# A change to a kernel

A Trainium2 kernel in raw Bass. Each change is traced through the code before it is run; then its result is given, and at the end why.

## The inputs

From the reference program:

~~~python
D_MODEL = 1024
BATCH = 1
SEQ = 512
DEPTH = 1
GLA_HEADS = 4
GLA_KEY_DIM = D_MODEL // 2
GLA_VALUE_DIM = D_MODEL
GLA_HEAD_K = GLA_KEY_DIM // GLA_HEADS
GLA_HEAD_V = GLA_VALUE_DIM // GLA_HEADS
GATE_RANK = 16
GATE_NORMALIZER = 16.0
CHUNK = 64
POOL_GROUPS = 4
POOL_WIDTH = D_MODEL // 2
POOL_GROUP_W = POOL_WIDTH // POOL_GROUPS
POOL_OUT_GROUP_W = D_MODEL // POOL_GROUPS
POOL_WINDOWS = (2, 4, 8, 16)
N_BRANCHES = 2
D_FF = -(-8 * D_MODEL // (3 * 256)) * 256
IN_WIDTH = 2 * GLA_KEY_DIM + 2 * GLA_VALUE_DIM + 2 * GATE_RANK + POOL_WIDTH + N_BRANCHES * D_MODEL
EPS = 1e-6
ATTN_HEADS = 8
ATTN_HEAD_DIM = 64
ATTN_WIDTH = ATTN_HEADS * ATTN_HEAD_DIM
DILATED_PATTERNS = ((128, 1), (512, 4), (2048, 16))
ATTN_BLOCK = 128
N_BUCKETS = 32
MAX_DISTANCE = 2048
NEG_INF = -1e30
HGRN_HEADS = 8
HGRN_KEY_DIM = 128
HGRN_VAL_DIM = 128
HGRN_FDIM = HGRN_HEADS * HGRN_KEY_DIM
HGRN_WIDTH = HGRN_HEADS * HGRN_VAL_DIM
HGRN_CHUNK = 64
_drawn_inputs = setup_inputs
def setup_inputs(seed=0):
    out = dict(first_inputs(seed))
    for name, value in second_inputs(seed + 1).items():
        if name != "x":
            out[name + "_2"] = value
    return out
def setup_inputs(seed=0):
    import zlib
    import numpy as np
    out = dict(_drawn_inputs(seed))
    spreads = {}
    factors = {'b_decay_fwd': 5.754,
     'b_decay_bwd': 5.541,
     'gla_norm': 3.584,
     'b_ada_2': 3.353,
     'norm_g_2': 2.896,
     'hgrn_onorm_g_2': 4.064,
     'hgrn_lb_2': 5.58}
    for name, (base, spread) in spreads.items():
        noise = np.random.default_rng([zlib.crc32(name.encode()), seed]).standard_normal(out[name].shape)
        drawn = base * np.exp(spread * noise) if base else spread * noise
        out[name] = __import__('jax').numpy.asarray(drawn.astype(out[name].dtype))
    for name, factor in factors.items():
        out[name] = (out[name] * factor).astype(out[name].dtype)
    return out
~~~

## The kernel

This version passes the check below. Parts that the changes do not touch are left out, as marked.

~~~python
import concourse.bass as bass
from concourse import mybir
from contextlib import ExitStack
import math
import numpy as np
P = 128
DM = 1024
L = 512
KT = DM // P
TT = L // P
GLA_HEADS, DK, DV, CHUNK = 4, 128, 256, 64
NCH = L // CHUNK
RANK = 16
LR = 2 * RANK
# ... lines 15 to 17 left out
D_FF = 2816
FT = D_FF // P
# ... lines 20 to 42 left out
U_LR, U_HEAD, U_C, U_POOL, U_BR, U_OUT = 0, 1, 17, 23, 24, 28
U_FIN, U_FOUT, U_ATT, U_HG, U_G2 = 32, 54, 70, 78, 94
U_BA, U_BB, U_OUT2, U_END = 102, 104, 108, 112
def first_tile(u):
    if u == 0:
        return 0
    if u <= U_POOL:
        return 2 * u - 1
    if u <= U_FOUT:
        return 53 + 2 * (u - U_BR)
    if u <= U_ATT:
        return 113 + (u - U_FOUT)
    if u <= U_BA:
        return 129 + 2 * (u - U_ATT)
    if u == U_BA + 1:
        return 197
    return 201 + 2 * (u - U_BB)
def shape_constants():
    f = np.float32
    ident = np.eye(P, dtype=f)
# ... lines 63 to 94 left out
def build(nc, inp, out):
# ... lines 96 to 102 left out
    raw = at("raw", 0, [P, 2, 16 * P])
    whi = at("whi", 16, [P, 2, 16 * P], f32r)
    wlo = at("wlo", 32, [P, 2, 16 * P], f32r)
    hhi = at("hhi", 48, [P, KT, L], f32r)
    hlo = at("hlo", 64, [P, KT, L], f32r)
# ... lines 108 to 110 left out
    ident = at("ident", S0, [P, P])
# ... lines 112 to 114 left out
    vcol = at("vcol", S0 + 1, [P, P])
# ... lines 116 to 138 left out
    vrow = at("vrow", A0 + 32, [P, P])
# ... lines 140 to 149 left out
    wlr = at("wlr", A0 + 58, [P, KT, LR])
# ... lines 151 to 216 left out
    with ctx:
        acc = [ctx.enter_context(nc.psum_tensor(f"acc{b}", [P, L], f32)) for b in range(4)]
        M = [ctx.enter_context(nc.psum_tensor(f"mid{b}", [P, L], f32)) for b in range(4)]
# ... lines 220 to 223 left out
        s_unit_in = [sem(f"unit_in{b}") for b in range(2)]
# ... lines 225 to 227 left out
        s_acc_full = sem("acc_full")
# ... lines 229 to 313 left out
        s_lr_in = sem("lr_in")
# ... lines 315 to 327 left out
        s_norm_lo = sem("norm_lo")
# ... lines 329 to 346 left out
        s_rows_in = sem("rows_in")
        s_col_mm = sem("col_mm")
        s_cols = sem("cols")
# ... lines 350 to 352 left out
        s_unit_hi = sem("unit_hi")
        s_unit_lo = sem("unit_lo")
# ... lines 355 to 370 left out
        def later(n):
            return not isinstance(n, int) or n > 0
        def x_rms_done(t):
            return (3, 5, 8, 10)[t]
        def nth(n):
            return n * KT
# ... lines 377 to 383 stand in the diff
            return M[d][:, n * DV:(n + 1) * DV] if n < 2 else M[2][:, d * DV:(d + 1) * DV]
        def cols(t, k):
            return t[:, ds(k, 1), :].rearrange("p a n -> p (a n)") if not isinstance(k, int) else t[:, k, :]
# ... lines 387 to 390 left out
        def used_before(u, lin=None):
            if isinstance(u, int) and lin is None:
                return first_tile(u - 1) if u >= 2 else 0
            return lin
        def split_hi(act, u, slot, n=16 * P, lin=None, head=False):
            act.wait_ge(s_unit_in[slot], (head_count if head else unit_count)(u, slot))
            if later(used_before(u, lin)):
                act.wait_ge(s_acc_full, used_before(u, lin))
            nc.scalar.activation(whi[:, slot, 0:n], raw[:, slot, 0:n], ACT.Copy).then_inc(s_unit_hi, 1)
        def split_lo(pool, u, slot, n=16 * P):
            pool.wait_ge(s_unit_hi, u + 1)
            nc.gpsimd.tensor_tensor(wlo[:, slot, 0:n], raw[:, slot, 0:n], whi[:, slot, 0:n].bitcast(f32),
                                    ALU.subtract).then_inc(s_unit_lo, 1)
        def unit_count(u, slot):
            if isinstance(u, int):
                return 32 * ((u + 1) // 2) if u < U_POOL else 32 * (u // 2)
            return (u - slot) * 16
# ... lines 408 to 414 stand in the diff
                h = whi[:, slot, k * ncol + j * P:k * ncol + (j + 1) * P]
                lo = wlo[:, slot, k * ncol + j * P:k * ncol + (j + 1) * P]
                nc.tensor.matmul(acc[bank][:, :], h, xh[:, k, :], start=(k == 0), stop=False)
                nc.tensor.matmul(acc[bank][:, :], h, xl[:, k, :], start=False, stop=False)
                last = nc.tensor.matmul(acc[bank][:, :], lo, xh[:, k, :], start=False, stop=(k == nk - 1))
            last.then_inc(s_acc_full, 1)
        def pe_part(bank, slot, j, k0, k1):
            for k in range(k0, k1):
                ws = slice(k * 2 * P + j * P, k * 2 * P + (j + 1) * P)
                nc.tensor.matmul(acc[bank][:, :], whi[:, slot, ws], hhi[:, k, :], start=(k == 0), stop=False)
                nc.tensor.matmul(acc[bank][:, :], whi[:, slot, ws], hlo[:, k, :], start=False, stop=False)
                last = nc.tensor.matmul(acc[bank][:, :], wlo[:, slot, ws], hhi[:, k, :], start=False,
                                        stop=(k == KT - 1))
            if k1 == KT:
                last.then_inc(s_acc_full, 1)
        def pe_values(bank, slot, pair, xh, xl):
            for t in (2 * pair, 2 * pair + 1):
                o = acc[bank][:, (t % 2) * DV:(t % 2 + 1) * DV]
                for k in range(KT):
                    h, lo = whi[:, slot, k * DV:(k + 1) * DV], wlo[:, slot, k * DV:(k + 1) * DV]
# ... lines 435 to 438 left out
            last.then_inc(s_acc_full, 1)
        def kview(w, c0, n):
            return w.rearrange("(k p) n -> p k n", p=P)[:, :, ds(c0, n)]
        def rawk(slot, nk, ncol, j0=0, n=None):
            return raw[:, slot, 0:nk * ncol].rearrange("p (k n) -> p k n", k=nk)[:, :, j0:j0 + (n or ncol)]
        def TL(u0, c, per=0, i=0):
            t = first_tile(u0) + c
            if isinstance(i, int):
                t += per * i
                return t % 4, t + 1, t // 4
            return t % 4, t + 1 + i * per, t // 4 + i * (per // 4)
# ... lines 450 to 461 left out
        def row_load(eng, name, r):
# ... lines 463 to 465 left out
            eng.dma_start(vrow[r:r + v.shape[0], :], v).then_inc(s_rows_in, 16)
        block = ctx.enter_context(nc.Block())
        @block.sync
        def _(sp):
            def load(u, slot, src, nk=KT, ncol=2 * P):
                raw_free(sp, u)
                sp.dma_start(rawk(slot, nk, ncol), src).then_inc(s_unit_in[slot], 32)
            def load_pair(u, slot, w, ca, cb):
                raw_free(sp, u)
                sp.dma_start(rawk(slot, KT, 2 * P, 0, P), kview(w, ca, P)).then_inc(s_unit_in[slot], 16)
                sp.dma_start(rawk(slot, KT, 2 * P, P, P), kview(w, cb, P)).then_inc(s_unit_in[slot], 16)
            xn = inp["x"][0].rearrange("(t p) d -> t p d", p=P)
            sp.dma_start(ident[:, :], inp["ident"]).then_inc(s_first_in, 16)
            for t in range(TT):
                sp.dma_start(xnat[:, t, :], xn[t]).then_inc(s_x_in[t], 16)
            sp.dma_start(wlr[:, :, :], kview(w_in, C_LR, LR)).then_inc(s_lr_in, 16)
            sp.dma_start(lr_sum[:, :], inp["strip_sum"]).then_inc(s_lr_in, 16)
# ... lines 483 to 520 left out
            def ffn_out_load(i, j):
# ... lines 522 to 524 left out
                sp.dma_start(rawk(j % 2, half, P), kview(src, i * 256 + (j // 2) * P, P))\
                    .then_inc(s_unit_in[j % 2], 32)
# ... lines 527 to 542 left out
            sp.wait_ge(s_acc_full, first_tile(U_ATT))
# ... lines 544 to 558 left out
            for wide, row in ((alpha_row, alpha_dram), (gain_row, inp["final_g_2"])):
                sp.dma_start(wide[:, :], bass.AP(tensor=row.tensor, offset=0, ap=[[0, P], [1, DM]]))\
                    .then_inc(s_rows_in, 16)
# ... lines 562 to 571 left out
        def _(act):
# ... lines 573 to 586 left out
            def norm_hi(n):
                for k in range(KT):
                    act.wait_ge(s_norm_ht, nth(n - 1) + k + 1)
                    A(hhi[:, k, :], nht[:, k % 2, :], ACT.Identity, bias=mod[:, k:k + 1]).then_inc(s_norm_hi, 1)
            nc.scalar.preload_act_table_set(LN_EXP)
            act.wait_ge(s_consts, 1)
            for t in range(TT):
# ... lines 594 to 603 left out
                if t == 0:
                    act.wait_ge(s_col_mm, 1)
                    A(vcol[:, R_NM:R_NM + KT], M[0][:, 0:KT], ACT.Copy).then_inc(s_cols, 1)
            act.wait_ge(s_cols, 1)
            for k in range(KT):
# ... lines 609 to 624 stand in the diff
            def head_evict_qk(h):
                for c, dst, sc in ((0, gq, DK ** -0.5), (1, gk, 1.0)):
                    b, full, _ = TL(U_HEAD, c, 8, h)
                    act.wait_ge(s_acc_full, full)
                    if later(h):
                        act.wait_ge(s_der, h * 6)
                    A(dst[:, :], acc[b][:, :], ACT.Copy, scale=sc).then_inc(s_acc_free[b], 1)
            for i in range(8):
                if i == 4:
                    head_evict_qk(0)
                    split_hi(act, 3, 0)
                if i == 7:
                    split_hi(act, 4, 1)
# ... lines 638 to 641 left out
                A(t, M[i % 4][:, :], ACT.Abs, bias=vcol[:, R_BF + i:R_BF + i + 1]).then_inc(s_la_abs, 1)
# ... lines 643 to 650 left out
            A(small[:, 24:32], vcol[:, R_C:R_C + KT], ACT.Sigmoid).then_inc(s_csig, 1)
            def head_evict_ga(h):
                for c in range(2):
                    b, full, _ = TL(U_HEAD, 2 + c, 8, h)
                    act.wait_ge(s_acc_full, full)
                    A(cols(sig_ga, h * 2 + c), acc[b][:, :], ACT.Sigmoid).then_inc(s_acc_free[b], 1)
            def head_evict_v(h):
                for c in range(2):
                    b, full, _ = TL(U_HEAD, 4 + c, 8, h)
                    act.wait_ge(s_acc_full, full)
# ... lines 661 to 663 left out
            def head_evict_r(h):
                for c in range(2):
                    b, full, _ = TL(U_HEAD, 6 + c, 8, h)
                    act.wait_ge(s_acc_full, full)
# ... lines 668 to 684 left out
            def gla_kdT(g):
                for d in range(2):
                    act.wait_ge(s_kd_tr, g * 2 + d + 1)
                    A(kdT[:, d, :, :].rearrange("p t k -> p (t k)"), M[d][:, :], ACT.Copy).then_inc(s_kdT, 1)
# ... lines 689 to 721 left out
            for j in range(2):
                split_hi(act, U_C + j + 1, (j + 1) % 2)
                for c in range(2):
                    b, full, _ = TL(U_C, 2 * j + c)
                    act.wait_ge(s_acc_full, full)
                    act.wait_ge(s_upad_zero, 1)
                    A(upad[:, 2 * j + c, PAD:PAD + L], acc[b][:, :], ACT.Copy).then_inc(s_acc_free[b], 1)
                if j == 0:
                    gla_kdT(g)
            for j in range(4):
                if j < 3:
                    split_hi(act, U_C + 3 + j, (3 + j) % 2)
                else:
                    act.wait_ge(s_pw_in, 16)
                    act.wait_ge(s_b_ready, 8)
                    A(pwhi[:, :], pwraw[:, :], ACT.Copy).then_inc(s_unit_hi, 1)
# ... lines 738 to 742 left out
                if j == 2:
                    for m in range(NG):
                        act.wait_ge(s_gfin, 2 * GLA_HEADS + 1)
                        act.wait_ge(s_pooled, m + 1)
                        A(phi[:, m, :], upad[:, m, PAD:PAD + L], ACT.Copy).then_inc(s_p_hi, 1)
                    for k in range(KT):
                        A(ohi[:, k, :], o_all[:, k, :], ACT.Copy).then_inc(s_o_hi, 1)
                for c in range(2):
                    b, full, _ = TL(U_C, 4 + 2 * j + c)
                    act.wait_ge(s_acc_full, full)
                    act.wait_ge(s_der, 6 * GLA_HEADS)
                    A(gbm[:, 2 * j + c, :], acc[b][:, :], ACT.Sigmoid).then_inc(s_acc_free[b], 1)
            for j in range(4):
                split_hi(act, U_BR + j + 1, (j + 1) % 2, lin=first_tile(U_POOL) if j == 0 else None)
                for c in range(2):
                    k = 2 * j + c
                    act.wait_ge(s_merged, k + 1)
                    A(mhi[:, k, :], sig_ga[:, k, :], ACT.Copy).then_inc(s_merge_hi, 1)
            act.wait_ge(s_merge_lo, KT)
            for j in range(4):
                for k in (2 * j, 2 * j + 1):
                    act.wait_ge(s_x_tr, KT + k + 1)
                    A(xres[:, k, :], M[k % 4][:, :], ACT.Copy).then_inc(s_x_res, 1)
# ... lines 766 to 889 left out
            def hg_evict_f(h):
                b, full, _ = TL(U_HG, 1, 4, h)
                act.wait_ge(s_acc_full, full)
# ... lines 893 to 895 left out
            def hg_evict_q(h):
                b, full, _ = TL(U_HG, 0, 4, h)
                act.wait_ge(s_acc_full, full)
# ... lines 899 to 903 left out
            def hg_evict_i(g):
                b, full, _ = TL(U_HG, 2, 4, g)
                act.wait_ge(s_acc_full, full)
                if not later(g):
                    act.wait_ge(s_av_tr, A_HEADS // 2)
                A(hi_[:, :], acc[b][:, :], ACT.Copy).then_inc(s_acc_free[b], 1)
            def hg_evict_z(g):
                b, full, _ = TL(U_HG, 3, 4, g)
                act.wait_ge(s_acc_full, full)
# ... lines 913 to 942 left out
            def hg_copies(g):
                act.wait_ge(s_h_itr, g + 1)
                A(hit[:, :, :].rearrange("p t v -> p (t v)"), M[0][:, :], ACT.Copy).then_inc(s_h_cp, 1)
                act.wait_ge(s_h_ktr, g + 1)
                A(hkT[:, :, :].rearrange("p t k -> p (t k)"), M[1][:, :], ACT.Copy).then_inc(s_h_cp, 1)
# ... lines 948 to 962 left out
            def gate_evict(k):
                b, full, _ = TL(U_G2, k)
                act.wait_ge(s_acc_full, full)
# ... lines 966 to 990 left out
            for j in range(2, 8):
# ... lines 992 to 996 left out
                if j == 5:
                    act.wait_ge(s_h_out, H_HEADS + 1)
                    for k in range(AW // P):
                        A(oahi[:, k, :], oa[:, k, :], ACT.Copy).then_inc(s_oa_hi, 1)
            for k in range(KT):
                A(hhi[:, k, :], ob[:, k, :], ACT.Copy).then_inc(s_ob_hi, 1)
            for u in range(U_BA, U_OUT2):
                split_hi(act, u + 1, (u + 1) % 2)
                if u > U_BB:
                    act.wait_ge(s_ob_lo, KT)
                    for k in (2 * (u - U_BB - 1), 2 * (u - U_BB - 1) + 1):
                        act.wait_ge(s_x_tr, 2 * KT + k + 1)
                        A(xmn[:, :, k * P:(k + 1) * P], M[k % 4][:, :].rearrange("p (t c) -> p t c", c=P), ACT.Copy)\
                            .then_inc(s_xm_nat, 1)
                if u >= U_BB:
                    for c in range(2):
                        k = 2 * (u - U_BB) + c
                        act.wait_ge(s_merge2, k + 1)
                        A(nhi[:, k, :], sgb[:, k, :], ACT.Copy).then_inc(s_n_hi, 1)
            split_hi(act, U_OUT2 + 1, 1)
            for k in (KT - 2, KT - 1):
                act.wait_ge(s_x_tr, 2 * KT + k + 1)
                A(xmn[:, :, k * P:(k + 1) * P], M[k % 4][:, :].rearrange("p (t c) -> p t c", c=P), ACT.Copy)\
                    .then_inc(s_xm_nat, 1)
# ... lines 1021 to 1027 stand in the diff
                    act.wait_ge(s_z_sq, h * TT + t)
# ... lines 1029 to 1034 stand in the diff
                act.wait_ge(s_z_sq, TT + t + 1)
                act.wait_ge(s_norm_rs, 3)
                A(xrs[:, t:t + 1], aden[:, 1, t:t + 1], ACT.Ln, bias=xss[:, t:t + 1], scale=1.0 / DM)\
                    .then_inc(s_ln, 1)
# ... lines 1039 to 1041 left out
                act.wait_ge(s_y_nat, t + 1)
                A(ynat[:, t, 0:L], ynat[:, t, 0:L], ACT.Copy, scale=xrs[:, t:t + 1]).then_inc(s_y_act, 1)
        @block.vector
        def _(dve):
# ... lines 1046 to 1055 stand in the diff
            V.memset(eps_col[:, :], EPS).then_inc(s_consts, 1)
            V.memset(eps2_col[:, :], EPS * EPS).then_inc(s_consts, 1)
            V.memset(gfac[:, :, :, :], 1.0).then_inc(s_consts, 1)
            V.memset(one_col[:, :], 1.0).then_inc(s_consts, 1)
# ... lines 1060 to 1073 left out
            def norm_split(n, g, rs=nrs, shift=False):
                def low(k):
                    dve.wait_ge(s_norm_hi, nth(n + 1) + k + 1)
                    h = hhi[:, k, :].bitcast(f32)
                    if shift:
                        V.scalar_tensor_tensor(hlo[:, k, :], nht[:, k % 2, :], mod[:, k:k + 1], h, ALU.add,
                                               ALU.subtract).then_inc(s_norm_lo, 1)
                    else:
                        V.tensor_tensor(hlo[:, k, :], nht[:, k % 2, :], h, ALU.subtract).then_inc(s_norm_lo, 1)
                for k in range(KT):
                    if k > 1:
                        dve.wait_ge(s_norm_lo, nth(n + 1) + k - 1)
# ... lines 1086 to 1105 left out
            dve.wait_ge(s_cols, 1)
            for k in range(KT):
                dve.wait_ge(s_norm_hi, k + 1)
                V.scalar_tensor_tensor(hlo[:, k, :], x_bank(k)[:, :], vcol[:, R_NM + k:R_NM + k + 1],
                                       hhi[:, k, :].bitcast(f32), ALU.mult, ALU.subtract).then_inc(s_norm_lo, 1)
# ... lines 1111 to 1113 left out
            dve.wait_ge(s_cols, 2)
            for i in range(8):
# ... lines 1116 to 1121 left out
                V.tensor_tensor(m[:, :], m[:, :], lt[:, i % 2, :], ALU.subtract).then_inc(s_la, 1)
# ... lines 1123 to 1126 left out
            dve.wait_ge(s_cols, 2)
# ... lines 1128 to 1130 left out
            V.tensor_tensor(lbt[:, 3, :], lb0, lbt[:, 2, :], ALU.subtract).then_inc(s_lb, 1)
            V.tensor_tensor(lbt[:, 4, :], lb1, lbt[:, 2, :], ALU.subtract).then_inc(s_lb, 1)
            dve.wait_ge(s_csig, 1)
            V.tensor_tensor(silu_c, vcol[:, R_C:R_C + KT], small[:, 24:32], ALU.mult).then_inc(s_silu_c, 1)
# ... lines 1135 to 1143 left out
            def gla_derive(h):
                dve.wait_ge(*moved(U_HEAD, 0, 8, h))
                dve.wait_ge(*moved(U_HEAD, 1, 8, h))
# ... lines 1147 to 1229 left out
            for m, w in enumerate(POOL_WINDOWS):
# ... lines 1231 to 1254 left out
                V.scalar_tensor_tensor(u[:, PAD:L - PAD], sums[:, PAD:L - PAD], 1.0 / w, u[:, PAD:L - PAD],
                                       ALU.mult, ALU.subtract).then_inc(s_pool_mid, 1)
                dve.wait_ge(s_pool_edge, 2 * m + 2)
                for side, c0 in ((0, 0), (1, L - PAD)):
                    V.tensor_tensor(u[:, c0:c0 + PAD], edges[:, side * PAD:(side + 1) * PAD], u[:, c0:c0 + PAD],
                                    ALU.subtract).then_inc(s_pool_side if side == 0 else s_pooled, 1)
# ... lines 1261 to 1273 left out
            for k in range(KT):
                b, full, free = TL(U_POOL, k)
                dve.wait_ge(s_acc_full, full)
# ... lines 1277 to 1279 left out
            for k in range(KT):
                b, full, free = TL(U_BR, k)
                dve.wait_ge(s_acc_full, full)
# ... lines 1283 to 1287 left out
                V.tensor_tensor(mlo[:, k, :], sig_ga[:, k, :], mhi[:, k, :].bitcast(f32), ALU.subtract)\
                    .then_inc(s_merge_lo, 1)
            norm_zero(0)
            for k in range(KT):
                b, full, free = TL(U_OUT, k)
                dve.wait_ge(s_acc_full, full)
# ... lines 1294 to 1297 left out
                V.scalar_tensor_tensor(hlo[:, k, :], xres[:, k, :], vcol[:, R_NF + k:R_NF + k + 1],
                                       hhi[:, k, :].bitcast(f32), ALU.mult, ALU.subtract).then_inc(s_norm_lo, 1)
            def ada_tile(n, slot):
# ... lines 1301 to 1304 left out
                dve.wait_ge(s_ada_step, n * 3 + 1)
                V.tensor_tensor(w[:, 0:4, :], w[:, 0:4, :], w[:, 4:8, :], ALU.add).then_inc(s_ada_step, 1)
                dve.wait_ge(s_ada_step, n * 3 + 2)
                V.tensor_tensor(w[:, 0:2, :], w[:, 0:2, :], w[:, 2:4, :], ALU.add).then_inc(s_ada_step, 1)
# ... lines 1309 to 1315 stand in the diff
                    bu, full, ufree = TL(U_FIN, 2 * j + 1, 4, i)
                    dve.wait_ge(s_norm_rs, 1)
                    dve.wait_ge(s_acc_full, gfull)
                    V.tensor_tensor(fsg[:, j, :], acc[bg][:, :], nrs[:, :], ALU.mult).then_inc(s_f_norm, 1)
# ... lines 1320 to 1322 left out
                    dve.wait_ge(s_acc_full, full)
                    dve.wait_ge(s_acc_free[bg], gfree + 1)
                    V.tensor_tensor(faa[:, j, :], fsg[:, j, :], acc[bu][:, :], ALU.mult)\
                        .then_inc(s_acc_free[bu], 1)
# ... lines 1327 to 1332 stand in the diff
            V.memset(faa[:, 1, :], 0.0).then_inc(s_mid_acc, 1)
            dve.wait_ge(s_norm_zero, 2)
            def ffn_out(i, last=False):
                for j in range(4):
                    b, full, free = TL(U_FOUT, j, 4, i)
                    dve.wait_ge(s_acc_full, full)
# ... lines 1339 to 1341 left out
                    if later(i * 4 + j):
# ... lines 1343 to 1360 left out
            dve.wait_ge(s_f_norm, FT + 1)
            ffn_out(0)
            dve.wait_ge(s_ada_used, FT + 2)
            V.tensor_tensor(mod[:, :], M[2][:, 0:24], vcol[:, R_ADA:R_ADA + 24], ALU.add).then_inc(s_mod, 1)
# ... lines 1365 to 1368 left out
            V.tensor_tensor(mid_col, g2_col, vcol[:, R_NFIN:R_NFIN + KT], ALU.mult).then_inc(s_mod, 1)
# ... lines 1370 to 1379 left out
            dve.wait_ge(s_unit_hi, U_ATT + 2)
            dve.wait_ge(s_unit_lo, U_ATT + 1)
            V.tensor_tensor(wlo[:, 1, :], raw[:, 1, :], whi[:, 1, :].bitcast(f32), ALU.subtract).then_inc(s_unit_lo, 1)
# ... lines 1383 to 1439 left out
            def hg_factors(g):
# ... lines 1441 to 1450 left out
                V.tensor_tensor(hkd[:, :].rearrange("p (n c) -> p n c", c=P),
                                b[:, :, P - 1:P].to_broadcast([P, TT, P]), b, ALU.subtract).then_inc(s_h_df, 1)
                for lev in range(LEVELS):
# ... lines 1454 to 1459 left out
                    V.tensor_tensor(ww[:, :, half:], bb[:, :, half:], mid, ALU.subtract).then_inc(s_h_df, 1)
# ... lines 1461 to 1544 left out
            for k in range(KT):
                b, full, _ = TL(U_BA, k)
                dve.wait_ge(s_acc_full, full)
                dve.wait_ge(*moved(U_G2, k))
                V.tensor_tensor(sga[:, k, :], sga[:, k, :], acc[b][:, :], ALU.mult).then_inc(s_acc_free[b], 1)
            for k in range(KT):
                b, full, free = TL(U_BB, k)
                dve.wait_ge(s_acc_full, full)
# ... lines 1553 to 1558 left out
                V.tensor_tensor(nlo[:, k, :], sgb[:, k, :], nhi[:, k, :].bitcast(f32), ALU.subtract)\
                    .then_inc(s_n_lo, 1)
            dve.wait_ge(s_rows_in, 12 * 16 + 32)
            dve.wait_ge(s_xm_nat, KT)
            def z_tile(h, t):
                b, full, free = TL(U_OUT2, h * TT + t)
                z, cs = ynat[:, t, h * L:(h + 1) * L], slice(h * L, (h + 1) * L)
                dve.wait_ge(s_acc_full, full)
# ... lines 1567 to 1569 left out
            def y_first(t):
                dve.wait_ge(s_z_sq, t + 1)
                V.tensor_tensor(ynat[:, t, 0:L], ynat[:, t, 0:L], gain_row[:, 0:L], ALU.mult).then_inc(s_y_nat, 1)
            def y_second(t):
                dve.wait_ge(s_z_rs, t + 1)
                V.scalar_tensor_tensor(ynat[:, t, L:DM], ynat[:, t, L:DM], xrs[:, t:t + 1], gain_row[:, L:DM],
# ... lines 1576 to 1584 stand in the diff
                if t > 0:
                    y_second(t - 1)
            y_second(TT - 1)
        @block.gpsimd
        def _(pool):
            nc.gpsimd.memset(vrow[:, :], 0.0).then_inc(s_pool_prep, 1)
# ... lines 1591 to 1596 left out
            for c in range(3):
                pool.dma_start(wup[c * LR:c * LR + RANK, 0, :], inp["w_decay_up_fwd"][0]).then_inc(s_wup_in, 16)
                pool.dma_start(wup[c * LR + RANK:(c + 1) * LR, 1, :], inp["w_decay_up_bwd"][0]).then_inc(s_wup_in, 16)
            pool.dma_start(mask_src[:, :, :], inp["masks"]).then_inc(s_mask_src, 16)
# ... lines 1601 to 1606 stand in the diff
            lows = slice(2 * LR, 3 * LR)
# ... lines 1608 to 1614 stand in the diff
            with pool.Fori(0, GLA_HEADS) as i:
                split_lo(pool, i * 4 + 3, 0)
                split_lo(pool, i * 4 + 4, 1)
                split_lo(pool, i * 4 + 5, 0)
                pool.wait_ge(s_unit_lo, i * 4 + 7)
            for u in range(GLA_HEADS * 4 + 3, U_POOL):
                split_lo(pool, u, 1 - u % 2)
            pool.wait_ge(s_unit_hi, U_POOL + 1)
            nc.gpsimd.tensor_tensor(pwlo[:, :], pwraw[:, :], pwhi[:, :].bitcast(f32), ALU.subtract)\
                .then_inc(s_unit_lo, 1)
            def unit_pairs(start, end, n=16 * P):
# ... lines 1626 to 1633 stand in the diff
            with pool.Fori(0, H_HEADS) as i:
                split_lo(pool, i * 2 + (U_HG + 2), 0)
                pool.wait_ge(s_unit_lo, i * 2 + (U_HG + 4))
            unit_pairs(U_G2 + 2, U_END)
        @block.tensor
        def _(pe):
            mm = nc.tensor.matmul
            def tile(u0, c, slot, j, per=0, i=0, nk=KT, ncol=2 * P, xh=hhi, xl=hlo):
                b, _, free = TL(u0, c, per, i)
                if later(free):
                    pe.wait_ge(s_acc_free[b], free)
                pe_tile(b, slot, j, nk, ncol, xh, xl)
            def unit_as_ready(u0, slot, ready, base, per=2, xh=hhi, xl=hlo, nk=KT):
# ... lines 1647 to 1649 left out
                for k in range(nk):
                    pe.wait_ge(ready, base + k + 1)
                    for j, (b, free) in enumerate(banks):
# ... lines 1653 to 1655 left out
                        mm(o, whi[:, slot, js], xh[:, k, :], start=(k == 0), stop=False)
                        mm(o, whi[:, slot, js], xl[:, k, :], start=False, stop=False)
                        last = mm(o, wlo[:, slot, js], xh[:, k, :], start=False, stop=(k == nk - 1))
                        if k == nk - 1:
                            last.then_inc(s_acc_full, 1)
            def units(u0, n, xh=hhi, xl=hlo, nk=KT, ncol=2 * P, ready=None, base=0):
                per = ncol // P
                for m in range(n):
                    pe.wait_ge(s_unit_lo, u0 + m + 1)
# ... lines 1665 to 1669 left out
            def keep_clock(bank, n):
                for _ in range(n):
                    mm(bank[:, L - P:], ident[:, :], ident[:, :], start=True, stop=True, skip_group_check=True)
            def norm_mean(n):
# ... lines 1674 to 1676 left out
                if n == 1:
# ... lines 1678 to 1680 left out
                    keep_clock(M[0], 6)
# ... lines 1682 to 1685 left out
                    keep_clock(M[0], 10)
# ... lines 1687 to 1689 left out
            nc.tensor.transpose(M[0][:, 0:KT], grow[:, :], ident[0:KT, 0:KT]).then_inc(s_col_mm, 1)
            for t in range(TT):
                keep_clock(x_bank(KT - 1), (17, 0, 5, 0)[t])
                pe.wait_ge(s_x_n, t + 1)
                for k in range(KT):
                    if t == 0 and k == 4:
                        pe.wait_ge(s_cols, 1)
                    last = nc.tensor.transpose(x_bank(k)[:, t * P:(t + 1) * P], xnat[:, t, k * P:(k + 1) * P],
# ... lines 1698 to 1722 stand in the diff
            def first_lo(bank, j):
                for k in range(KT):
# ... lines 1725 to 1732 stand in the diff
            mm(M[2][0:A_HEADS, 0:BW - L], relb[0:N_BUCKETS + 1, :], hot[:, L:BW], start=True, stop=True)\
                .then_inc(s_bias_mm, 1)
            def head_tiles(h, c, j):
                tile(U_HEAD, c, c // 2 % 2, j, 8, h)
            def decay(i):
                if i == 1:
                    pe.wait_ge(s_cols, 2)
                if i == 2:
                    pe.wait_ge(s_bias_row, 2)
                if i > 3:
# ... lines 1743 to 1760 stand in the diff
                    if d == 0:
                        pe.wait_ge(s_gfin, g * 2 + 1)
                        pe.wait_ge(s_b_ready, 8)
                    for t in range(TT):
                        for c in range(2):
                            cs = slice(t * P + c * CHUNK, t * P + (c + 1) * CHUNK)
                            mm(M[2 + d][c * CHUNK:(c + 1) * CHUNK, cs], ke[:, d, cs], qe[:, d, cs], start=True,
                               stop=True, skip_group_check=True)
                for t in range(TT):
                    for d in range(2):
                        near = slice(t * P + d * CHUNK, t * P + (d + 1) * CHUNK)
                        far = slice(t * P + (1 - d) * CHUNK, t * P + (2 - d) * CHUNK)
                        last = mm(M[2 + d][d * CHUNK:(d + 1) * CHUNK, far], kd[:, d, near], qe[:, d, far], start=True,
                                  stop=True, skip_group_check=True)
# ... lines 1775 to 1777 left out
            def gla_key_transposes(g, d):
                pe.wait_ge(s_gfac, g * 6 + 3 * d + 2)
                for t in range(TT):
                    last = nc.tensor.transpose(M[d][:, t * P:(t + 1) * P], kf[:, d, t * P:(t + 1) * P], ident[:, :])
                last.then_inc(s_kd_tr, 1)
            def gla_kv(g):
                pe.wait_ge(s_kdT, g * 2 + 2)
                pe.wait_ge(*moved(U_HEAD, 4, 8, g))
                pe.wait_ge(*moved(U_HEAD, 5, 8, g))
                for d in range(2):
                    for n in range(2):
                        t = n if d == 0 else TT - 1 - n
                        last = mm(state_bank(d, n), kdT[:, d, t, :], gv[:, t, :], start=True, stop=True,
                                  skip_group_check=True)
                    last.then_inc(s_kv, 1)
                pe.wait_ge(s_gmask, g * 3 + 3)
                for d in range(2):
                    t = 2 - d
                    last = mm(state_bank(d, 2), kdT[:, d, t, :], gv[:, t, :], start=True, stop=True,
                              skip_group_check=True)
                last.then_inc(s_kv, 1)
            def gla_out(g):
                pe.wait_ge(s_gst, g * 6 + 6)
                for j in range(2):
                    js = slice(j * P, (j + 1) * P)
                    for t in range(TT):
                        mm(M[j][:, t * P:(t + 1) * P], gv[:, t, js], ga_sc[:, t, :], start=(t == 0), stop=False,
                           skip_group_check=True)
# ... lines 1806 to 1820 left out
            def head_iteration(h, gla):
                g = h - 1
                if gla:
                    pe.wait_ge(s_unit_lo, h * 4 + U_HEAD + 1)
# ... lines 1825 to 1827 left out
                pe.wait_ge(s_unit_lo, h * 4 + U_HEAD + 2)
# ... lines 1829 to 1844 left out
                pe.wait_ge(s_unit_lo, h * 4 + U_HEAD + 3)
# ... lines 1846 to 1849 left out
                pe.wait_ge(s_unit_lo, h * 4 + U_HEAD + 4)
# ... lines 1851 to 1858 left out
            pe.wait_ge(s_unit_lo, U_C + 1)
# ... lines 1860 to 1862 left out
            pe.wait_ge(s_unit_lo, U_C + 1 + 1)
# ... lines 1864 to 1870 left out
            for m in range(2, 6):
                pe.wait_ge(s_unit_lo, U_C + m + 1)
# ... lines 1873 to 1878 left out
            pe.wait_ge(s_unit_lo, U_POOL + 1)
            for gr_ in range(NG):
                pe.wait_ge(s_p_lo, gr_ + 1)
                for j in range(2):
# ... lines 1883 to 1888 left out
                    mm(acc[b][:, :], pwlo[:, ws], phi[:, gr_, :], start=False, stop=True)\
                        .then_inc(s_acc_full, 1)
# ... lines 1891 to 1904 left out
            def ada_tile(n, slot):
                pe.wait_ge(s_ada_sum, n + 1)
                mm(M[2][:, ds(n, 1)], ada[:, slot, 0, :], one_col[:, :], start=True, stop=True,
                   skip_group_check=True).then_inc(s_ada_used, 1)
            def gate_up(i, j):
                pe.wait_ge(s_unit_lo, i * 2 + U_FIN + j + 1)
                tile(U_FIN, 2 * j, j, 0, 4, i)
                tile(U_FIN, 2 * j + 1, j, 1, 4, i)
                ada_tile(i * 2 + j, j)
# ... lines 1914 to 2022 left out
            def hg_levels(g, levels):
# ... lines 2024 to 2027 left out
                for n in levels:
# ... lines 2029 to 2032 left out
                    for t in range(TT):
                        if n == 0:
                            for c in range(0, P, STRIP):
                                cs = slice(t * P + c, t * P + c + STRIP)
                                last = mm(M[2][c:c + STRIP, cs], hk[:, cs], hq[:, cs], start=True, stop=True,
                                          skip_group_check=True)
                        elif n <= S_LEVELS:
                            out = M[3][:, (n - 1) * 64 + t * 16:(n - 1) * 64 + (t + 1) * 16]
                            for c in range(0, P, STRIP):
                                cs = slice(t * P + c, t * P + c + STRIP)
                                last = mm(out[c:c + STRIP, :].rearrange("p (b c) -> p b c", c=half), hw[:, n - 1, cs],
                                          right_halves(hw[:, n - 1, cs], n - 1), start=True, stop=True,
                                          skip_group_check=True)
# ... lines 2046 to 2058 left out
            def hg_out(g):
# ... lines 2060 to 2062 left out
                for t in range(TT):
                    mm(M[2][:, t * P:(t + 1) * P], hit[:, t, :], hsc[:, t, :], start=(t == 0), stop=False,
                       skip_group_check=True)
# ... lines 2066 to 2159 left out
~~~

## The check

Each version is built for the chip and then run in the instruction-level simulator with its race detector on. The run must end, and the outputs must be finite and agree with the reference within bounds. A version can fail by a data race, a semaphore race, a deadlock, NaN or inf, wrong values, a read of memory that it has not written, or a refusal by the build. The simulator fills memory that was never written with NaN and refuses most reads of bytes that still belong to an earlier tile. The race detector takes semaphore waits and drains, with what follows from them, as order. Queue order serves between TensorE's matmuls and transposes, except in the row-tile case below; on another engine it does not order a compute instruction's write after an earlier compute instruction's read, whatever the distance. It also counts as data races, when nothing orders them, two engines on one PSUM bank and 32-partition quadrant, reads included; two matmuls from different row tiles of one tiling mode into one bank and quadrant; and two Pool instructions in which different Q7 cores both read or both write the same 16 partitions, the cores being counted from each operand's start partition. A wait on an engine's compute instruction covers its earlier compute instructions. Most reads of SBUF or PSUM bytes last written under another tensor's name are refused, padding included.

## Change 1, to the kernel above

~~~diff
--- before.py
+++ after.py
@@ -377,7 +377,7 @@
         def added(n):
             return n * KT - (n == 2)
         def x_bank(k):
-            return acc[k] if k < 4 else M[k - 4]
+            return acc[(1, 2, 0, 3)[k]] if k < 4 else M[k - 4]
         def score_bank(q, a):
             return {3: (a, 0), 2: (2 + a, 0), 0: (2 + a, 3 * P), 1: (a, 0)}[q]
         def state_bank(d, n):
@@ -408,7 +408,7 @@
         def head_count(u, slot):
             return unit_count(u, slot) if isinstance(u, int) else (u + 1 - slot) * 16
         def raw_free(sp, u):
-            if later(u - 1):
+            if later(u - 2):
                 sp.wait_ge(s_unit_lo, u - 1)
         def pe_tile(bank, slot, j, nk, ncol, xh, xl):
             for k in range(nk):
@@ -609,16 +609,16 @@
                 act.wait_ge(s_x_tr, k + 1)
                 A(hhi[:, k, :], x_bank(k)[:, :], ACT.Identity, scale=vcol[:, R_NM + k:R_NM + k + 1])\
                     .then_inc(s_norm_hi, 1)
-            split_hi(act, 1, 0)
-            act.wait_ge(s_col_mm, 2)
-            A(vcol[:, KT:P], acc[3][:, KT:P], ACT.Copy).then_inc(s_cols, 1)
+            act.wait_ge(s_unit_hi, 2)
+            split_hi(act, 2, 1)
             b, full, _ = TL(U_LR, 0)
             act.wait_ge(s_acc_full, full)
             A(lrT[:, :], acc[b][:, :], ACT.Copy).then_inc(s_acc_free[b], 1)
+            act.wait_ge(s_col_mm, 2)
+            A(vcol[:, KT:P], acc[3][:, KT:P], ACT.Copy).then_inc(s_cols, 1)
             act.wait_ge(s_bias_mm, 2)
             A(brow[:, 0:L], M[3][0:A_HEADS, :], ACT.Copy).then_inc(s_bias_row, 1)
             A(brow[:, L:BW], M[2][0:A_HEADS, 0:BW - L], ACT.Copy).then_inc(s_bias_row, 1)
-            split_hi(act, 2, 1)
             act.wait_ge(s_lr3, 1)
             A(lr3[:, :], M[0][:, :], ACT.Copy).then_inc(s_lr3, 1)
             act.wait_ge(s_cols, 2)
@@ -1021,7 +1021,6 @@
             nc.scalar.preload_act_table_set(LN_EXP)
             act.wait_ge(s_out_half, 1)
             split_hi(act, U_OUT2 + 2, 0, lin=first_tile(U_OUT2))
-            split_hi(act, U_OUT2 + 3, 1, lin=first_tile(U_OUT2) + TT)
             def z_square(h, t):
                 act.wait_ge(s_z, h * TT + t + 1)
                 if h + t > 0:
@@ -1029,6 +1028,8 @@
                 A(zsq[:, :], ynat[:, t, h * L:(h + 1) * L], ACT.Square, accum_out=aden[:, h, t:t + 1])\
                     .then_inc(s_z_sq, 1)
             for t in range(TT):
+                if t == 2:
+                    split_hi(act, U_OUT2 + 3, 1, lin=first_tile(U_OUT2) + TT)
                 z_square(0, t)
             for t in range(TT):
                 z_square(1, t)
@@ -1046,10 +1047,10 @@
             V = nc.vector
             def hold(a=0):
                 V.memset(tick[:, a * 6:a * 6 + 1], 0.0)
-            def dve_low(u, slot):
+            def dve_low(u, slot, n=16 * P):
                 dve.wait_ge(s_unit_lo, u)
                 dve.wait_ge(s_unit_hi, u + 1)
-                V.tensor_tensor(wlo[:, slot, :], raw[:, slot, :], whi[:, slot, :].bitcast(f32), ALU.subtract)\
+                V.tensor_tensor(wlo[:, slot, 0:n], raw[:, slot, 0:n], whi[:, slot, 0:n].bitcast(f32), ALU.subtract)\
                     .then_inc(s_unit_lo, 1)
             for n, started in enumerate((s_gfin, s_a_out, s_apv, s_h_out, s_h_rs, s_unit_hi, s_unit_lo)):
                 V.memset(tick[:, n + 1:n + 2], 0.0).then_inc(started, 1)
@@ -1309,7 +1310,7 @@
                 dve.wait_ge(s_ada_step, n * 3 + 3)
                 V.tensor_tensor(w[:, 0, :], w[:, 0, :], w[:, 1, :], ALU.add).then_inc(s_ada_sum, 1)
             dve.wait_ge(s_silu_c, 1)
-            with dve.Fori(0, FT // 2) as i:
+            def gate_up(i, n=16 * P):
                 for j in range(2):
                     ada_tile(i * 2 + j, j)
                     bg, gfull, gfree = TL(U_FIN, 2 * j, 4, i)
@@ -1327,6 +1328,10 @@
                     dve.wait_ge(s_f_hi, i * 2 + j + 1)
                     V.tensor_tensor(cols(alo, i * 2 + j), faa[:, j, :], cols(ahi, i * 2 + j).bitcast(f32),
                                     ALU.subtract).then_inc(s_f_lo, 1)
+                    dve_low(i * 2 + (U_FIN + 2 + j), j, n)
+            with dve.Fori(0, FT // 2 - 1) as i:
+                gate_up(i)
+            gate_up(FT // 2 - 1, FT // 2 * P)
             V.tensor_tensor(nrs[:, :], nrs[:, :], nrs[:, :], ALU.mult).then_inc(s_f_norm, 1)
             dve.wait_ge(s_f_lo, FT)
             V.memset(faa[:, 0, :], 0.0).then_inc(s_norm_zero, 1)
@@ -1576,9 +1581,8 @@
                                        ALU.mult, ALU.mult).then_inc(s_y_dve, 1)
             for t in range(TT):
                 z_tile(0, t)
-                if t > 0:
-                    y_first(t - 1)
-            y_first(TT - 1)
+            for t in range(TT):
+                y_first(t)
             V.tensor_scalar(xss, aden[:, 0, :], 1.0 / DM, EPS, ALU.mult, ALU.add).then_inc(s_norm_rs, 1)
             for t in range(TT):
                 z_tile(1, t)
@@ -1601,6 +1605,9 @@
             e = inp["edge"]
             pool.dma_start(edge[:, :, :].rearrange("p g c -> p (g c)"),
                           bass.AP(tensor=e.tensor, offset=0, ap=[[0, P], [1, NG * 2 * PAD]])).then_inc(s_edge_in, 16)
+            pool.wait_ge(s_unit_in[0], 32)
+            nc.gpsimd.tensor_copy(whi[:, 0, :], raw[:, 0, :]).then_inc(s_unit_hi, 1)
+            split_lo(pool, 1, 0)
             pool.wait_ge(s_wup_in, 6 * 16)
             nc.gpsimd.tensor_copy(wup3[:, :, :], wup[:, :, :]).then_inc(s_pool_prep, 1)
             pool.wait_ge(s_pool_prep, 4)
@@ -1608,7 +1615,6 @@
             nc.gpsimd.tensor_tensor(wup3[lows, :, :], wup[lows, :, :], wup3[lows, :, :].bitcast(f32), ALU.subtract)\
                 .then_inc(s_pool_prep, 1)
             pool.wait_ge(s_pool_prep, 5)
-            split_lo(pool, 1, 0)
             split_lo(pool, 2, 1)
             pool.wait_ge(s_mask_src, 16)
             nc.gpsimd.tensor_copy(masks[:, :, :], mask_src[:, :, :]).then_inc(s_masks, 1)
@@ -1626,8 +1632,9 @@
                 with pool.Fori(0, (end - start) // 2) as i:
                     split_lo(pool, i * 2 + start, 0, n)
                     split_lo(pool, i * 2 + start + 1, 1, n)
-            unit_pairs(U_BR, U_FOUT)
-            unit_pairs(U_FOUT, U_ATT, FT // 2 * P)
+            unit_pairs(U_BR, U_FIN + 2)
+            pool.wait_ge(s_unit_lo, U_FOUT + 2)
+            unit_pairs(U_FOUT + 2, U_ATT, FT // 2 * P)
             split_lo(pool, U_ATT, 0)
             pool.wait_ge(s_unit_lo, U_ATT + 2)
             unit_pairs(U_ATT + 2, U_HG + 2)
@@ -1698,25 +1705,12 @@
                                                ident[:, :])
                     if t == TT - 1:
                         last.then_inc(s_x_tr, 1)
-            pe.wait_ge(s_lr_in, 32)
-            b, _, _ = TL(U_LR, 0)
-            strips = P // LR
-            pe.wait_ge(s_norm_lo, 1)
-            keep_clock(acc[b], 8)
-            for m in range(KT // strips):
-                pe.wait_ge(s_norm_lo, (m + 1) * strips)
-                for h in (hhi, hlo):
-                    for c in range(strips):
-                        k = m * strips + c
-                        last = mm(acc[b][c * LR:(c + 1) * LR, :], wlr[:, k, :], h[:, k, :].bitcast(f32),
-                                  start=(m == 0 and h is hhi), stop=(m == 1 and h is hlo), skip_group_check=True)
-                if m == 0:
-                    pe.wait_ge(s_rows_in, 12 * 16)
-                    nc.tensor.transpose(acc[3][:, 0:P], vrow[:, :], ident[:, :]).then_inc(s_col_mm, 1)
-                if m == 1:
-                    last.then_inc(s_acc_full, 1)
-            def first_hi(bank, j):
-                for k in range(KT):
+            b_q, _, _ = TL(U_HEAD, 0)
+            b_k, _, _ = TL(U_HEAD, 1)
+            pe.wait_ge(s_unit_hi, U_HEAD + 1)
+            for k in range(KT):
+                pe.wait_ge(s_norm_lo, max(k, 1) + 1)
+                for bank, j in ((b_q, 0), (b_k, 1)):
                     h = whi[:, 0, k * 2 * P + j * P:k * 2 * P + (j + 1) * P]
                     mm(acc[bank][:, :], h, hhi[:, k, :], start=(k == 0), stop=False)
                     mm(acc[bank][:, :], h, hlo[:, k, :], start=False, stop=False)
@@ -1725,8 +1719,18 @@
                     lo = wlo[:, 0, k * 2 * P + j * P:k * 2 * P + (j + 1) * P]
                     last = mm(acc[bank][:, :], lo, hhi[:, k, :], start=False, stop=(k == KT - 1))
                 last.then_inc(s_acc_full, 1)
-            b_q, _, _ = TL(U_HEAD, 0)
-            b_k, _, _ = TL(U_HEAD, 1)
+            pe.wait_ge(s_lr_in, 32)
+            b, _, _ = TL(U_LR, 0)
+            strips = P // LR
+            for m in range(KT // strips):
+                for h in (hhi, hlo):
+                    for c in range(strips):
+                        k = m * strips + c
+                        last = mm(acc[b][c * LR:(c + 1) * LR, :], wlr[:, k, :], h[:, k, :].bitcast(f32),
+                                  start=(m == 0 and h is hhi), stop=(m == 1 and h is hlo), skip_group_check=True)
+            last.then_inc(s_acc_full, 1)
+            pe.wait_ge(s_rows_in, 12 * 16)
+            nc.tensor.transpose(acc[3][:, 0:P], vrow[:, :], ident[:, :]).then_inc(s_col_mm, 1)
             pe.wait_ge(s_bias_src, 32)
             mm(M[3][0:A_HEADS, :], relb[0:N_BUCKETS + 1, :], hot[:, 0:L], start=True, stop=True)\
                 .then_inc(s_bias_mm, 1)
@@ -1743,18 +1747,15 @@
                     pe.wait_ge(s_b_ready, i - 3)
                 mm(M[i % 4][:, :], wup3[:, i // 4, (i % 4) * P:(i % 4 + 1) * P], lr3[:, :], start=True, stop=True)\
                     .then_inc(s_up_mm, 1)
-            pe.wait_ge(s_unit_hi, U_HEAD + 1)
-            first_hi(b_q, 0)
+            pe.wait_ge(s_unit_lo, U_HEAD + 1)
+            first_lo(b_q, 0)
             pe.wait_ge(*moved(U_LR, 0))
             mm(M[0][:, :], lr_sum[:, :], lrT[:, :], start=True, stop=True).then_inc(s_lr3, 1)
-            first_hi(b_k, 1)
+            first_lo(b_k, 1)
             pe.wait_ge(s_pool_prep, 5)
             pe.wait_ge(s_lr3, 3)
             for i in range(4):
                 decay(i)
-            pe.wait_ge(s_unit_lo, U_HEAD + 1)
-            first_lo(b_q, 0)
-            first_lo(b_k, 1)
             def gla_scores(g):
                 for d in range(2):
                     pe.wait_ge(s_der, g * 6 + 3 * d + 3)
~~~

### Trace

1. The hunks, in order.
 - `x_bank` permutes acc: k=0..3 maps to acc1, acc2, acc0, acc3.
 - `raw_free` skips its wait when u-1 ≤ 1, so u=2 no longer waits `s_unit_lo >= 1`.
 - ACT: `split_hi(act,1,0)` is replaced by a wait `s_unit_hi >= 2`; `split_hi(2,1)` moves earlier, and the vcol copy moves after the lrT copy.
 - ACT end: `split_hi(U_OUT2+3)` moves into the z loop at t=2.
 - `dve_low` gains n; the DVE FFN loop becomes `gate_up` with a `dve_low` per j, the last trip peeled.
 - `y_first` moves to a loop of its own.
 - Pool: hi copy and lo split of unit 1 move early; `unit_pairs` ranges are cut.
 - PE: the unit 1 hi tiles come before the LR group, and the lo tiles are placed between the lr3 and decay work.

2. Banks. `first_tile(0)=0`, so TL(U_LR,0) gives t=0: bank 0, full 1. TL(U_HEAD,0): `first_tile(1)=1`, bank 1, full 2, free 0; TL(U_HEAD,1): bank 2, full 3. Old x_bank(0), x_bank(1) were acc0, acc1. The new order frees acc1 and acc2 first (k=0,1) and acc0 at k=2. The first PE matmul waits `s_norm_lo >= max(0,1)+1 = 2`, hence x_bank(0) and x_bank(1) have been read by DVE; `s_norm_lo` k follows hhi k, so ACT's read of those banks is finished too. The norm_mean and `keep_clock(x_bank(KT-1))` uses still name M[3].

3. Does start=True at k=0 overwrite a bank still being read? b_q=acc1 = x_bank(0), b_k=acc2 = x_bank(1); both read before norm_lo 2. LR writes acc0 = x_bank(2), after norm_lo 8. The vrow transpose writes acc3 = x_bank(3), also after norm_lo 8. The removed `keep_clock(acc[b],8)` took nothing else with it. Closed by `pe.wait_ge(s_norm_lo, max(k, 1) + 1)`.

4. `s_acc_full` order: LR increments first (1), then first_lo(b_q) (2), first_lo(b_k) (3). This agrees with full values 1, 2, 3.

5. Unit 1 hi. `unit_count(1,0)=32*(2//2)=32`; Pool waits `s_unit_in[0] >= 32`, then copies into whi slot 0 and increments `s_unit_hi`. The initial value: DVE's memset loop over `(…, s_unit_hi, s_unit_lo)` increments both once, standing for unit 0, so Pool brings hi to 2. ACT waits `s_unit_hi >= 2` before `split_hi(2,1)`, whose increment gives 3. Can the Pool increment precede DVE's? Only the total is then tested at 2, and both are needed, so a wait for 2 meets only both. `split_lo(1)` waits hi ≥ 2, hence its own copy is done. ACT's later increment comes after its wait, so the counter has no ambiguous value.

6. Is a GpSimd copy from f32 raw to f32r whi legal, and does it round like ACT's? wup3 is built by `nc.gpsimd.tensor_copy(wup3, wup)` followed by a subtract with `.bitcast(f32)`, the same form. Pool touches SBUF only. The wait on `s_unit_in[0]` covers the load of raw, and whi slot 0 has no earlier reader.

7. `raw_free` for u=2: slot 1 raw, its first load; nothing earlier used slot 1 by this numbering. u=3 gives later(1) true, wait `s_unit_lo >= 2`: DVE's tick plus unit 1's lo, which is the right number. u=2 formerly waited for 1, the tick itself. If anything read raw slot 1 earlier it would be in unprinted lines; xnat and wlr are separate names.

8. ACT/PE circularity. ACT: norm_hi over k, wait hi 2, `split_hi(2,1)` with wait `s_unit_in[1] >= unit_count(2,1)=32`, and `used_before(2)=first_tile(1)=1`, so `s_acc_full >= 1`. LR finish increments this without needing ACT after norm_hi. PE next needs `s_rows_in` and then bias matmuls. Then ACT copies lrT, waits `s_col_mm >= 2`, copies vcol and `s_cols` reaches 2.
 Does whi slot 1 have its former reader covered? It has none before unit 2. DVE's waits on `s_cols` follow its norm_lo work. No circle.

9. PE middle: bias matmuls write M[3] and M[2], x_bank(7) and x_bank(6). They follow norm_lo 8, so the reads are over. ACT reads them after `s_bias_mm >= 2`. `first_lo` needs `s_unit_lo >= U_HEAD+1 = 2`: tick plus Pool's unit 1. Next `mm(M[0])` needs moved(U_LR,0), ACT's lrT increment. x_bank(4)=M[0] was read before norm_lo 8. decay(0) writes M[0] after `s_lr3 >= 3`; decay(2) waits `s_bias_row >= 2`, decay(1) waits `s_cols >= 2`. What of M[3] under decay(3)? It follows decay(2)'s wait in PE order.

10. The vcol copy reads acc3, moved after lrT. Who next writes acc3? Tile 3 is U_HEAD c=2 on bank 3, with free from TL: t//4 = 3//4 = 0, so `later(free)` is false and there is no acc_free wait. decay(1) waits `s_cols >= 2` before it, as `for i in range(4): decay(i)` precedes head tiles. That closes it. The Pool early copy also precedes the vrow handling? `memset(vrow)` stays ahead.

11. Pool order and hang. Pool now waits on `s_unit_in[0] >= 32` before the wup work; SP's load of unit 1 waits nothing (u-1=0). Pool's `wup` loads and mask DMAs are issued before it. Then `split_lo(2,1)` waits `s_unit_hi >= 3`, ACT's, which needs LR on PE, which needs Pool only for `s_unit_hi` 2. Pool's mask copy comes after it: masks are required by later work. wup3 pool_prep 5 comes before `split_lo(2,1)`. No circle.

12. FFN lows. Pool does `unit_pairs(U_BR, U_FIN+2)`: 24..33, ten units, even. DVE `dve_low(i*2+34+j, j, n)`: for i=0..9, units 34..53; i=10 (peeled, FT//2=11) gives 54, 55 with n=11*128=1408. U_FOUT=54, so Pool waits `s_unit_lo >= 56` and resumes at 56 with n=1408 up to 70. Counts close: units 34..55 are 22 = FT increments. DVE waits `s_unit_lo >= u`, `s_unit_hi >= u+1`.

13. Does wlo's overwrite have its reader ordered? Unit 34 in slot 0 overwrites wlo of unit 32, read by PE tiles 0,1 of i=0. Formerly Pool relied on ACT's `split_hi` waiting `used_before`, acc_full = first_tile(u-1): first_tile(33)=first_tile(32)+2, all of unit 32's tiles. DVE waits `s_unit_hi >= 35`, and additionally `s_acc_full >= full` of its own trip. Closed.

14. Deadlock in `gate_up`: at (i,j), DVE needs hi of unit 34+2i+j, which ACT must make in its FFN part, whose lines are left out. That split needs tiles of unit 32+2i+j, whose up tile DVE has already waited for, and raw unit loaded after `s_unit_lo >= u-1`, i.e. units through u-2 done. That prior low is DVE's previous or Pool's. For u=34, `s_unit_lo >= 33` comes from Pool; slot 1 likewise. DVE waits `s_f_hi` from ACT before it; if ACT issues the split ahead of evictions or after them, both its inputs stand. PE's next unit needs lo u+1, arriving from DVE one trip ahead. Unit 33's low remains Pool's, with hi 34 coming from ACT before the loop or in the first trip. Unit 55's raw: the ffn_out load, j=1, `half=FT//2` presumably, matching 1408.

15. Loop-register form: `dve_low(i * 2 + (U_FIN + 2 + j))` passes an expression to waits, as Pool's `split_lo(pool, i * 2 + start)` does. `gate_up(FT//2-1)` with integer i makes TL return the t-based tuple: for i=10, c=2j, t=first_tile(32)+2j+40; first_tile(32)=69, so bank (109+2j)%4=1 or 3, full 110 or 112, and free 27 equals 69//4+10=27. `cols` with int k returns a 2D slice. `ada_tile(20+j, j)` appears with slots unchanged.

16. Tail: `z_square` t=0,1 come before `split_hi(111)`, which waits `s_acc_full >= first_tile(108)+4 = 253`; its z tiles for h=0 are reached by DVE's `z_tile(0,t)`, which frees banks without y_first. `split_hi` at t=2 needs the four h=0 tiles of units 108 and 109 complete; PE produces four tiles in four banks with free values from earlier evictions, so it does not need z_square(0,2). `y_first(t)` waits `s_z_sq >= t+1`, still before norm_rs. The `V.tensor_scalar(xss, aden[:,0,:])` follows y_first(3), hence `s_z_sq >= 4`. ACT's y_act waits on y_nat as before. z_tile(1) depends on lo of 110, 111, which follow ACT and not y_first.

17. In-place race: y_first writes ynat[:,t,0:L] after z_square(0,t) read it; `s_z_sq` covers that. DVE reading its own z_tile output: z_sq follows `s_z`, completion-attached.

18. Forecast: no fault was met on the printed lines. The riskiest access is the early hi tile into acc1 and acc2 while the x banks drain, closed by `s_norm_lo >= max(k,1)+1`; next the DVE lows, closed by `s_unit_lo >= u` and `s_unit_hi >= u+1`. The unprinted ACT FFN lines leave some residual chance of a hang.

Verdict before the run: it passes the check (chance of passing: 77 in 100).

### Result

The version passed the check. It also gave the right result on a Trainium2 chip.

## Why change 1 passed

A near version failed with a semaphore race:

~~~text
SemaphoreRace: Pool (I-3550) increments semaphore 236:unit_lo from 1 to 2 and is not ordered after SP (I-191)'s wait for it >= 1, which can be met by DVE (I-1853) (incremented it to 1) and also by this update: on hardware the wait may pass after either.
~~~

From that version to this one:

~~~diff
--- before.py
+++ after.py
@@ -409,5 +409,5 @@
             return unit_count(u, slot) if isinstance(u, int) else (u + 1 - slot) * 16
         def raw_free(sp, u):
-            if later(u - 1):
+            if later(u - 2):
                 sp.wait_ge(s_unit_lo, u - 1)
         def pe_tile(bank, slot, j, nk, ncol, xh, xl):
~~~

The fragile place is the second increment of `s_unit_lo`. DVE's start loop ticks `s_unit_hi` and then `s_unit_lo`. In the near version SP waited `s_unit_lo >= 1` before loading unit 2. Pool's early `split_lo(pool, 1, 0)` follows `s_unit_in[0] >= 32` and `s_unit_hi >= 2`. That second wait covers DVE's hi tick, but not the lo tick after it. Nor is Pool's increment ordered after SP's wait, so either DVE or Pool could meet that wait, as the message says.

The kernel before the change had the same wait. There ACT's `split_hi(act, 1, 0)` came after `act.wait_ge(s_consts, 1)`; that DVE memset follows the ticks, and a wait on an engine's compute instruction covers its earlier compute instructions. Pool's increment thus came after DVE's.

`if later(u - 2)` drops the wait for u=2. The load itself needs none: on the printed lines unit 2 is the first load into raw slot 1. For u=3 the wait is for 2, which needs both increments. The third, for unit 2, follows ACT's wait for LR, which follows DVE's `s_norm_lo`, so it comes after DVE's tick; Pool's own order, and ACT's wait `s_unit_hi >= 2`, do not let it stand in for unit 1's, which Pool issues first.

The rule comes from the message and the check. The supplied result reports a correct chip run of this version; the near version on a chip: not run.

The trace in hindsight. The forecast was right, but the deciding question was only half put. Step 7 found the dropped wait harmless for memory and the u=3 wait for 2 right; it never asked which increments could meet the old wait for 1. Step 5 asked that for `s_unit_hi` alone.

False: step 16, "first_tile(108)+4 = 253"; 201 + 2*4 = 209, plus 4 is 213. Step 8, "DVE's waits on `s_cols` follow its norm_lo work"; the wait for 1 stands before the norm_lo loop, and only the waits for 2 follow it. Step 1, "the lo tiles are placed between the lr3 and decay work"; `first_lo(b_q, 0)` stands before the lr3 matmul, and only `first_lo(b_k, 1)` is between.

Step 14 rested on left-out ACT lines and guessed `half`; the passing run settles both doubts for the simulator, and the reported chip run gave the right result.

To carry over. When a producer is moved ahead of work that had ordered it after a start-up tick of the same semaphore, list every increment that could meet each low-valued wait, and check that the wait needs all of them, or that each increment it does not need is ordered after that wait, or that the new waits cover that tick and not just an earlier one on the same engine; a wait that neither the load nor anything after it needs can be dropped.
